# A change to a kernel

A Trainium2 kernel in raw Bass. Each change is traced through the code before it is run; then its result is given, and at the end why.

## The inputs

From the reference program:

~~~python
D_MODEL = 1024
BATCH = 1
SEQ = 256
DEPTH = 2
N_MIXERS = 2
N_CONV_LAYERS = (DEPTH + 1) // 2
N_ATTN_LAYERS = DEPTH // 2
D_FF = 2816
CONV_WIDTH = 3
HEAD_DIM = 64
N_Q_HEADS = D_MODEL // HEAD_DIM
N_KV_HEADS = 4
GROUP = N_Q_HEADS // N_KV_HEADS
WINDOW = 128
BLOCK = 128
ROPE_THETA = 10000.0
RMS_EPS = 1e-6
kernel_name = "hybrid_shortconv_swa_sink_macaron"
_drawn_inputs = setup_inputs
def setup_inputs(seed: int = 0) -> dict:
    key = jax.random.key(seed)
    ks = jax.random.split(key, 20)
    D, F = D_MODEL, D_FF
    qkv_w = (N_Q_HEADS + 2 * N_KV_HEADS) * HEAD_DIM
    def nrm(k, shape, fan_in):
        return jax.random.normal(k, shape, jnp.float32) * (fan_in ** -0.5)
    def gain(k, shape):
        return 1.0 + 0.05 * jax.random.normal(k, shape, jnp.float32)
    x = jax.random.normal(ks[0], (BATCH, SEQ, D), jnp.float32)
    positions = jnp.broadcast_to(jnp.arange(SEQ, dtype=jnp.int32)[None, :], (BATCH, SEQ))
    return {
        "x": x,
        "positions": positions,
        "ln_ff1": gain(ks[1], (DEPTH, D)),
        "w_ff1_in": nrm(ks[2], (DEPTH, D, 2 * F), D),
        "w_ff1_out": nrm(ks[3], (DEPTH, F, D), F),
        "ln_mix": gain(ks[4], (DEPTH, D)),
        "ln_ff2": gain(ks[5], (DEPTH, D)),
        "w_ff2_in": nrm(ks[6], (DEPTH, D, 2 * F), D),
        "w_ff2_out": nrm(ks[7], (DEPTH, F, D), F),
        "conv_w_in": nrm(ks[8], (N_CONV_LAYERS, D, 3 * D), D),
        "conv_kernel": nrm(ks[9], (N_CONV_LAYERS, CONV_WIDTH, D), CONV_WIDTH),
        "conv_w_out": nrm(ks[10], (N_CONV_LAYERS, D, D), D),
        "attn_w_qkv": nrm(ks[11], (N_ATTN_LAYERS, D, qkv_w), D),
        "attn_sinks": 0.5 * jax.random.normal(ks[12], (N_ATTN_LAYERS, N_Q_HEADS), jnp.float32),
        "attn_w_o": nrm(ks[13], (N_ATTN_LAYERS, N_Q_HEADS * HEAD_DIM, D), N_Q_HEADS * HEAD_DIM),
        "ln_final": gain(ks[14], (D,)),
    }
def setup_inputs(seed=0):
    import zlib
    import numpy as np
    out = dict(_drawn_inputs(seed))
    spreads = {}
    factors = {'attn_sinks': 8.0}
    for name, (base, spread) in spreads.items():
        noise = np.random.default_rng([zlib.crc32(name.encode()), seed]).standard_normal(out[name].shape)
        drawn = base * np.exp(spread * noise) if base else spread * noise
        out[name] = __import__('jax').numpy.asarray(drawn.astype(out[name].dtype))
    for name, factor in factors.items():
        out[name] = (out[name] * factor).astype(out[name].dtype)
    return out
~~~

## The kernel

This version passes the check below. Parts that the changes do not touch are left out, as marked.

~~~python
from contextlib import ExitStack
import math
import numpy as np
import concourse.bass as bass
from concourse import mybir
F32 = mybir.dt.float32
F32R = mybir.dt.float32r
I32 = mybir.dt.int32
ALU = mybir.AluOpType
ACT = mybir.ActivationFunctionType
AX = mybir.AxisListType
P = 128
D = 1024
SEQ = 256
NT = SEQ // P
KD = D // P
F = 2816
UNIT = 256
NJ = F // UNIT
W = 512
HALF = KD // 2
HD = 64
# ... lines 23 to 27 left out
FF, CONV, ATTN = "ff", "conv", "attn"
STAGES = [FF, CONV, FF, FF, ATTN, FF]
IN_UNITS = {FF: NJ, CONV: 3 * D // W, ATTN: (NQ + 2 * NKV) * HD // W}
OUT_UNITS = {FF: NJ, CONV: D // UNIT, ATTN: D // UNIT}
IN_BASE = [sum(IN_UNITS[k] for k in STAGES[:s]) for s in range(len(STAGES) + 1)]
OUT_BASE = [sum(OUT_UNITS[k] for k in STAGES[:s]) for s in range(len(STAGES) + 1)]
FF_INDEX = {0: 0, 2: 1, 3: 2, 5: 3}
WARM_UP = 18
PIECES = 4
# ... lines 37 to 41 left out
def two_pi_parts(count, bits):
    parts, rest = [], 2 * math.pi
# ... lines 44 to 57 left out
BATCH_LAST = [1, 5, 7, 11]
# ... lines 59 to 64 left out
def build(nc, x_in, positions, ln_ff1, w_ff1_in, w_ff1_out, ln_mix, ln_ff2, w_ff2_in, w_ff2_out,
# ... lines 66 to 70 left out
    with ExitStack() as ctx:
        def sb(name, shape, dt=F32):
            return ctx.enter_context(nc.sbuf_tensor(name, shape, dt))
        def sem(name):
            return ctx.enter_context(nc.semaphore(name))
        raw_in = sb("raw_in", [P, KD, W])
        raw_out = sb("raw_out", [P, 2, D])
        in_hi = sb("in_hi", [P, 2, KD, W], F32R)
        in_lo = sb("in_lo", [P, 2, KD, W], F32R)
        out_hi = sb("out_hi", [P, 2, 2, D], F32R)
        out_lo = sb("out_lo", [P, 2, 2, D], F32R)
        x = sb("x", [P, NT, D])
        xT_hi = sb("xT_hi", [P, KD, SEQ], F32R)
        xT_lo = sb("xT_lo", [P, KD, SEQ], F32R)
        hT_hi = sb("hT_hi", [P, 2, 2, SEQ], F32R)
        hT_lo = sb("hT_lo", [P, 2, 2, SEQ], F32R)
        y_hi = sb("y_hi", [P, KD, SEQ], F32R)
        y_lo = sb("y_lo", [P, KD, SEQ], F32R)
        pair = sb("pair", [P, 2, W])
# ... lines 90 to 95 stand in the diff
        sink = sb("sink", [P, NQ])
        neg_sink = sb("neg_sink", [P, NQ])
        freq = sb("freq", [P, HD // 2])
        pos_i = sb("pos_i", [P, NT], I32)
        pos_f = sb("pos_f", [P, NT])
        angle = sb("angle", [P, NT, HD // 2])
        turns = sb("turns", [P, NT, HD // 2])
        sin_t = sb("sin_t", [P, NT, HD // 2])
        cos_t = sb("cos_t", [P, NT, HD // 2])
# ... lines 105 to 110 stand in the diff
        neg_max = sb("neg_max", [P, NT, NQ])
        sink_arg = sb("sink_arg", [P, NT, NQ])
        sink_exp = sb("sink_exp", [P, NT, NQ])
        prob_sum = sb("prob_sum", [P, NT, NQ])
        denom = sb("denom", [P, NT, NQ])
# ... lines 116 to 121 stand in the diff
        z_tok = scratch[:, 1024:2048].rearrange("p (t n) -> p t n", t=NT)
        PAD = SEQ + 2
        z_feat = scratch[:, 2048:2048 + KD * PAD].rearrange("p (k n) -> p k n", k=KD)
        conv_at = 2048 + KD * PAD
        conv_buf = scratch[:, conv_at:conv_at + KD * SEQ].rearrange("p (k n) -> p k n", k=KD)
        q_tok = scratch[:, 0:1024].rearrange("p (t n) -> p t n", t=NT)
        kd_tok = scratch[:, 1024:2048].rearrange("p (t n) -> p t n", t=NT)
        o_tok = kd_tok
        v_tok = scratch[:, 2048:2560].rearrange("p (t n) -> p t n", t=NT)
# ... lines 131 to 134 left out
        fin = scratch[:, D:3 * D].rearrange("p (t n) -> p t n", t=NT)
        acc = [[ctx.enter_context(nc.psum_tensor(f"acc{t}{h}", [P, W], F32)) for h in range(2)] for t in range(NT)]
        proj = [ctx.enter_context(nc.psum_tensor(f"proj{t}", [P, W], F32)) for t in range(NT)]
        tp = [ctx.enter_context(nc.psum_tensor(f"tp{i}", [P, W], F32)) for i in range(2)]
# ... lines 139 to 143 left out
        x_landed = [sem(f"x_landed{t}") for t in range(NT)]
# ... lines 145 to 147 left out
        in_landed = [sem(f"in_landed{q}") for q in range(PIECES)]
        out_landed = [sem(f"out_landed{h}") for h in range(2)]
        in_hi_done = sem("in_hi_done")
        in_lo_done = sem("in_lo_done")
        out_hi_done = sem("out_hi_done")
        out_lo_done = sem("out_lo_done")
        proj_done = sem("proj_done")
# ... lines 155 to 159 left out
        gained = sem("gained")
        xT_hi_done = sem("xT_hi_done")
        xT_lo_done = sem("xT_lo_done")
        sq_ready = sem("sq_ready")
        mean_ready = sem("mean_ready")
# ... lines 165 to 170 stand in the diff
        ident_ready = sem("ident_ready")
        consts_ready = sem("consts_ready")
        cols_ps = sem("cols_ps")
        cols_ready = sem("cols_ready")
        vec_step = sem("vec_step")
# ... lines 176 to 208 left out
        def gain_of(m, half):
            layer, which = divmod(m, 3)
# ... lines 211 to 214 left out
        def _(sp):
            def load_in(u, s, col, up=None, pieces=range(PIECES)):
                src = w_in[s].rearrange("(k p) n -> p k n", p=P)
                for q in pieces:
                    if not isinstance(u, int) or u >= 1:
                        sp.wait_ge(in_lo_done, PIECES * (u - 1) + q + 1)
                    ks = slice(2 * q, 2 * q + 2)
                    if up is None:
                        sp.dma_start(raw_in[:, ks, :], src[:, ks, bass.ds(col, W)]).then_inc(in_landed[q], 32)
                    else:
                        for n, at in enumerate((col, up)):
                            sp.dma_start(raw_in[:, ks, n * UNIT:(n + 1) * UNIT],
                                         src[:, ks, bass.ds(at, UNIT)]).then_inc(in_landed[q], 16)
# ... lines 228 to 246 left out
            for s, kind in enumerate(STAGES):
# ... lines 248 to 266 left out
                else:
# ... lines 268 to 273 left out
                    load_out(o + 3, s, 3 * UNIT)
# ... lines 275 to 278 left out
            for half in range(2):
                part = slice(half * W, (half + 1) * W)
                sp.wait_ge(fin_ready, 2 + half + 1)
                sp.dma_start(out[0, P:2 * P, part], fin[:, 1, part]).then_inc(stored, 16)
            sp.wait_ge(stored, 16 * (NT + 1))
        @block.gpsimd
        def _(pool):
            pool.memset(ident[:, :], 0.0).then_inc(ident_ready, 1)
            pool.wait_ge(ident_ready, 1)
            pool.affine_select(out=ident[:, :], in_=ident[:, :], compare_op=ALU.not_equal, fill=1.0, base=0,
                               pattern=[[-1, P]], channel_multiplier=1).then_inc(ident_ready, 1)
# ... lines 290 to 295 stand in the diff
            pool.affine_select(out=band[:, :], in_=band[:, :], compare_op=ALU.is_ge, fill=NEG, base=P,
                               pattern=[[-1, 2 * P]], channel_multiplier=1).then_inc(consts_ready, 1)
            pool.memset(z_feat[:, :, 0:2], 0.0).then_inc(pads_ready, 1)
            def rope_sums(n):
# ... lines 300 to 310 left out
                for to in dsts:
                    pool.tensor_tensor(to[:, :, 0, :], a[:, :, 0, :], b[:, :, 1, :], ALU.subtract).then_inc(rope_out, 1)
                    pool.tensor_tensor(to[:, :, 1, :], a[:, :, 1, :], b[:, :, 0, :], ALU.add).then_inc(rope_out, 1)
            for m in range(len(STAGES) + 1):
                for t in range(NT):
                    i = 2 * m + t
                    pool.wait_ge(sq_ready, i + 1)
                    pool.tensor_scalar(mean_sq[:, i:i + 1], sq_sum[:, i:i + 1], 1.0 / D, EPS,
                                       ALU.mult, ALU.add).then_inc(mean_ready, 1)
# ... lines 320 to 325 stand in the diff
        @block.scalar
        def _(act):
            def split_in(u, slot, pieces):
                for q in pieces:
                    act.wait_ge(in_landed[q], 32 * (u + 1))
                    if q == 0 and (not isinstance(u, int) or u >= 2):
                        act.wait_ge(proj_done, 2 * (u - 1))
                    act.activation(in_hi[:, slot, 2 * q:2 * q + 2, :], raw_in[:, 2 * q:2 * q + 2, :],
                                   ACT.Copy).then_inc(in_hi_done, 1)
            def split_out(o, slot, halves=(0, 1)):
                for h in halves:
                    act.wait_ge(out_landed[h], 16 * (o + 1))
                    if h == 0 and (not isinstance(o, int) or o >= 2):
                        act.wait_ge(out_used, o - 1)
                    act.activation(out_hi[:, slot, h, :], raw_out[:, h, :], ACT.Copy).then_inc(out_hi_done, 1)
            def split_late_out(s, n, halves=(0, 1)):
                slot = (IN_BASE[s + 1] - 1) % 2
                for h in halves:
                    act.wait_ge(out_landed[h], 16 * (OUT_BASE[s] + n + 1))
                    if h == 0:
                        act.wait_ge(proj_done, 2 * IN_BASE[s + 1])
                    k = late_out_at(n, h)
                    act.activation(in_hi[:, slot, k:k + 2, :],
                                   raw_out[:, h, :].rearrange("p (k n) -> p k n", k=2), ACT.Copy).then_inc(out_hi_done, 1)
            def norm_hi(m, t):
                for half in range(2):
                    act.wait_ge(gained, 4 * m + 2 * t + half + 1)
                    act.activation(xT_hi[:, half * HALF:(half + 1) * HALF, t * P:(t + 1) * P],
                                   pair[:, half, :].rearrange("p (k n) -> p k n", k=HALF),
                                   ACT.Copy).then_inc(xT_hi_done, 1)
            def squares(m, t):
                if m == 0:
                    act.wait_ge(x_landed[t], 16)
                else:
                    act.wait_ge(x_ready, 4 * (m - 1) + 2 * t + 2)
                i = 2 * m + t
# ... lines 362 to 377 stand in the diff
                              g.rearrange("l (k p) -> (l k) p", p=P)).then_inc(rows_landed, 16)
            act.dma_start(rows[GAIN_ROWS:GAIN_ROWS + CONV_ROWS, :],
                          conv_kernel[0].rearrange("w (k p) -> (w k) p", p=P)).then_inc(rows_landed, 16)
            rstd_col = [None]
            split_in(0, 0, (0,))
            norm_hi(0, 0)
            split_in(0, 0, (1, 2, 3))
# ... lines 385 to 387 left out
            for s, kind in enumerate(STAGES):
                u, o, m = IN_BASE[s], OUT_BASE[s], s
                rstd_col[0] = rstd[:, 2 * m:2 * m + 2]
                next_u = IN_BASE[s + 1] if s + 1 < len(STAGES) else None
                if kind == FF:
                    c = NJ * FF_INDEX[s]
# ... lines 394 to 428 stand in the diff
                        if n == 0:
                            act.wait_ge(rstd_ready, 2 * m + t + 1)
                        if 1 <= n <= 2:
                            act.wait_ge(z_ready, 2 * (n - 1) + t + 1)
                        if n == 3:
                            act.wait_ge(b_ps, t + 1)
                        act.activation(c_tok[:, t, :], proj[t][:, :], ACT.Copy,
                                       scale=rstd_col[0][:, t:t + 1]).then_inc(c_ready, 1)
                    def z_to_features(half, t):
                        act.wait_ge(z_ps, 2 * half + t + 1)
                        act.activation(z_feat[:, half * HALF:(half + 1) * HALF, 2 + t * P:2 + (t + 1) * P],
                                       tp4[t], ACT.Copy).then_inc(z_feat_ready, 1)
                    def y_hi_conv(half, t):
                        act.wait_ge(y_f_ready, 2 * half + t + 1)
                        act.activation(y_hi[:, half * HALF:(half + 1) * HALF, t * P:(t + 1) * P],
                                       pair[:, t, :].rearrange("p (k n) -> p k n", k=HALF),
                                       ACT.Copy).then_inc(y_hi_done, 1)
# ... lines 446 to 475 left out
                else:
                    def v_rows(t):
                        act.wait_ge(proj_done, 2 * u + t + 1)
                        act.wait_ge(rstd_ready, 2 * m + t + 1)
                        act.activation(v_tok[:, t, :], proj[t][:, 256:512], ACT.Copy,
                                       scale=rstd_col[0][:, t:t + 1]).then_inc(v_ready, 1)
                    def qk_out(n):
                        act.wait_ge(qk_ps, n + 1)
                        t = n % 2
                        to = kT[:, :, t * P:(t + 1) * P] if n < 2 else \
                            qT[:, HALF * (n // 2 - 1):HALF * (n // 2), t * P:(t + 1) * P]
                        act.activation(to, tp4[t], ACT.Copy).then_inc(qkT_ready, 1)
# ... lines 488 to 500 left out
                    def probs_out(g):
# ... lines 502 to 504 left out
                        act.activation(pT[:, g % 2, :], pT_ps[g // 6][:, :], ACT.Copy).then_inc(probT_ready, 1)
                    def y_hi_attn(b):
                        act.wait_ge(o_ps_T, b + 1)
                        half, t = divmod(b, 2)
                        act.activation(y_hi[:, half * HALF:(half + 1) * HALF, t * P:(t + 1) * P],
                                       tp4[oT_ps[b]], ACT.Copy).then_inc(y_hi_done, 1)
# ... lines 511 to 572 left out
        def _(dve):
# ... lines 574 to 578 left out
            def split_in(u, slot, pieces):
                for q in pieces:
                    dve.wait_ge(in_hi_done, PIECES * u + q + 1)
                    dve.tensor_tensor(in_lo[:, slot, 2 * q:2 * q + 2, :], raw_in[:, 2 * q:2 * q + 2, :],
                                      in_hi[:, slot, 2 * q:2 * q + 2, :].bitcast(F32),
                                      ALU.subtract).then_inc(in_lo_done, 1)
            def split_out(o, slot, halves=(0, 1)):
                for h in halves:
                    dve.wait_ge(out_hi_done, 2 * o + h + 1)
                    dve.tensor_tensor(out_lo[:, slot, h, :], raw_out[:, h, :], out_hi[:, slot, h, :].bitcast(F32),
                                      ALU.subtract).then_inc(out_lo_done, 1)
            def split_late_out(s, n, halves=(0, 1)):
                slot = (IN_BASE[s + 1] - 1) % 2
                for h in halves:
                    dve.wait_ge(out_hi_done, 2 * (OUT_BASE[s] + n) + h + 1)
                    k = late_out_at(n, h)
                    dve.tensor_tensor(in_lo[:, slot, k:k + 2, :],
# ... lines 596 to 603 stand in the diff
                        dve.wait_ge(acc_half, FF_INDEX[m - 1] + 1)
# ... lines 605 to 610 stand in the diff
                norm_gain(m, t)
                norm_rest(m, t)
            def norm_gain(m, t):
                for half in range(2):
                    n = 4 * m + 2 * t + half
# ... lines 616 to 618 left out
                    dve.tensor_tensor(pair[:, half, :].rearrange("p (k n) -> p k n", k=HALF), tp4[half],
                                      gain_of(m, half), ALU.mult).then_inc(gained, 1)
            def norm_rest(m, t):
                for half in range(2):
                    n = 4 * m + 2 * t + half
                    ks, ts = slice(half * HALF, (half + 1) * HALF), slice(t * P, (t + 1) * P)
# ... lines 625 to 640 stand in the diff
                dve.wait_ge(pos_landed, 48)
                step(dve.tensor_copy(pos_f[:, :], pos_i[:, :]))
                for t in range(NT):
                    step(dve.tensor_scalar(angle[:, t, :], freq[:, :], pos_f[:, t:t + 1], None, ALU.mult))
                magic = 1.5 * 2.0 ** 23
                step(dve.tensor_scalar(turns[:, :, :], angle[:, :, :], 1.0 / (2 * math.pi), magic, ALU.mult, ALU.add))
                step(dve.tensor_scalar(turns[:, :, :], turns[:, :, :], -magic, None, ALU.add))
                for part in two_pi_parts(4, 8):
                    step(dve.scalar_tensor_tensor(out=angle[:, :, :], in0=turns[:, :, :], scalar=-part,
                                                  in1=angle[:, :, :], op0=ALU.mult, op1=ALU.add))
                top = 3.1415925
                step(dve.tensor_scalar(angle[:, :, :], angle[:, :, :], top, -top, ALU.min, ALU.max))
                step(dve.scalar_tensor_tensor(out=turns[:, :, :], in0=angle[:, :, :], scalar=-1.0,
                                              in1=angle[:, :, :], op0=ALU.mult, op1=ALU.max))
                dve.tensor_scalar(turns[:, :, :], turns[:, :, :], -1.0, math.pi / 2, ALU.mult, ALU.add).then_inc(trig_arg, 1)
                dve.tensor_scalar(neg_sink[:, :], sink[:, :], -1.0, None, ALU.mult).then_inc(vec_step, 1)
                steps[0] += 1
            rstd_col = [None]
            dve.wait_ge(cols_ps, 1)
            dve.tensor_copy(cols[:, :], proj[1][:, 0:GAIN_ROWS + CONV_ROWS]).then_inc(cols_ready, 1)
            dve.wait_ge(cols_ready, 1)
            norm_gain(0, 0)
            split_in(0, 0, (0,))
            norm_rest(0, 0)
            split_in(0, 0, (1, 2, 3))
            norm_lo(0, 1)
            for s, kind in enumerate(STAGES):
                u, o, m = IN_BASE[s], OUT_BASE[s], s
                rstd_col[0] = rstd[:, 2 * m:2 * m + 2]
# ... lines 670 to 703 stand in the diff
                        dve.wait_ge(c_ready, 2 * half + t + 1)
                        if half == 1:
                            dve.wait_ge(z_ps, t + 1)
                        dve.scalar_tensor_tensor(out=z_tok[:, t, :], in0=proj[t][:, :],
                                                 scalar=rstd_col[0][:, t:t + 1], in1=c_tok[:, t, :],
                                                 op0=ALU.mult, op1=ALU.mult).then_inc(z_ready, 1)
                    def taps(half):
                        dve.wait_ge(z_feat_ready, 2 * half + 2)
                        dve.wait_ge(pads_ready, 1)
                        for tap in range(3):
                            for n in range(HALF):
                                k = half * HALF + n
                                at = GAIN_ROWS + tap * KD + k
                                src, to = z_feat[:, k, tap:tap + SEQ], conv_buf[:, k, :]
                                if tap == 0:
                                    dve.tensor_scalar(to, src, cols[:, at:at + 1], None,
                                                      ALU.mult).then_inc(conv_step, 1)
                                else:
                                    dve.wait_ge(conv_step, half * 12 + (tap - 1) * HALF + n + 1)
                                    dve.scalar_tensor_tensor(out=to, in0=src, scalar=cols[:, at:at + 1], in1=to,
                                                             op0=ALU.mult, op1=ALU.add).then_inc(conv_step, 1)
                    def y_rows(half, t):
# ... lines 726 to 729 left out
                        dve.tensor_tensor(pair[:, t, :].rearrange("p (k n) -> p k n", k=HALF), tp4[t],
                                          conv_buf[:, half * HALF:(half + 1) * HALF, t * P:(t + 1) * P],
                                          ALU.mult).then_inc(y_f_ready, 1)
                    def y_lo_conv(half, t):
                        ks, ts = slice(half * HALF, (half + 1) * HALF), slice(t * P, (t + 1) * P)
                        dve.wait_ge(y_hi_done, 2 * half + t + 1)
                        dve.tensor_tensor(y_lo[:, ks, ts], pair[:, t, :].rearrange("p (k n) -> p k n", k=HALF),
                                          y_hi[:, ks, ts].bitcast(F32), ALU.subtract).then_inc(y_lo_done, 1)
# ... lines 738 to 765 left out
                else:
                    def rope_products(n):
                        unit, t = divmod(n, 2)
                        heads = NKV if unit == 0 else 8
                        dve.wait_ge(proj_done, 2 * (u + unit) + t + 1)
# ... lines 771 to 797 left out
                    def sink_args(b):
# ... lines 799 to 801 left out
                        dve.tensor_tensor(sink_arg[:, t, hs], neg_max[:, t, hs], neg_sink[:, hs],
                                          ALU.subtract).then_inc(sink_arg_ready, 1)
                    def normalise(b):
                        half, t = divmod(b, 2)
                        hs = slice(8 * half, 8 * half + 8)
                        last = BATCH_LAST[b]
                        dve.wait_ge(exp_done, exps_through(last))
# ... lines 809 to 814 left out
                        dve.wait_ge(pv_done, last + 1)
                        if b >= 2:
                            dve.wait_ge(o_ps_T, b - 1)
                        dve.tensor_tensor(o_tok[:, t, :].rearrange("p (h d) -> p h d", d=HD),
                                          o_ps[half][:, :].rearrange("p (h d) -> p h d", d=HD),
                                          inv_denom[:, t, hs].unsqueeze(2).to_broadcast([P, 8, HD]),
                                          ALU.mult).then_inc(o_ready, 1)
                    def y_lo_attn(b):
# ... lines 823 to 825 left out
                        dve.tensor_tensor(y_lo[:, ks, ts], tp4[oT_ps[b]], y_hi[:, ks, ts].bitcast(F32),
                                          ALU.subtract).then_inc(y_lo_done, 1)
                    dve.wait_ge(trig_ready, 2)
                    for t in range(NT):
                        dve.wait_ge(rstd_ready, 2 * m + t + 1)
                        for table in (cos_t, sin_t):
                            dve.tensor_scalar(table[:, t, :], table[:, t, :], rstd_col[0][:, t:t + 1], None,
                                              ALU.mult).then_inc(tables_ready, 1)
# ... lines 834 to 873 left out
                    split_late_out(s, 2, (1,))
                    mask_max(11)
                    sink_args(3)
                    split_late_out(s, 3)
# ... lines 878 to 884 stand in the diff
            for t in range(NT):
                i = 2 * len(STAGES) + t
                dve.wait_ge(rstd_ready, i + 1)
                for half in range(2):
                    part = slice(half * W, (half + 1) * W)
                    dve.scalar_tensor_tensor(out=fin[:, t, part], in0=x[:, t, part], scalar=rstd[:, i:i + 1],
                                             in1=g_fin[:, part], op0=ALU.mult, op1=ALU.mult).then_inc(fin_ready, 1)
        @block.tensor
        def _(pe):
            def project(m, u, t, slot, ks=range(KD), first=False, fresh=False):
                if 0 in ks and not first and not fresh:
                    pe.wait_ge(in_lo_done, PIECES * (u + 1))
                for k in ks:
                    if first and k % HALF == 0:
                        pe.wait_ge(xT_lo_done, 4 * m + 2 * t + k // HALF + 1)
                    if (fresh or first and t == 0) and k % 2 == 0:
                        pe.wait_ge(in_lo_done, PIECES * u + k // 2 + 1)
                    x_hi, x_lo = (a[:, k, t * P:(t + 1) * P] for a in (xT_hi, xT_lo))
                    pe.matmul(proj[t][:, :], x_hi, in_hi[:, slot, k, :], start=(k == 0), stop=False)
                    pe.matmul(proj[t][:, :], x_hi, in_lo[:, slot, k, :], start=False, stop=False)
                    last = pe.matmul(proj[t][:, :], x_lo, in_hi[:, slot, k, :], start=False, stop=(k == KD - 1))
                if KD - 1 in ks:
                    last.then_inc(proj_done, 1)
            def down(hi, lo, t, slot, kt, start, stop, passes=(0, 1, 2), late=None, halves=(0, 1)):
                w_hi, w_lo = (out_hi, out_lo) if late is None else (in_hi, in_lo)
                for n in passes:
                    a, w = ((hi, w_hi), (hi, w_lo), (lo, w_hi))[n]
                    for half in halves:
# ... lines 913 to 916 left out
                        last = pe.matmul(acc[t][half][:, :], a, part,
                                         start=(start and n == 0), stop=(stop and n == 2))
                return last
            def down_hidden(c, o, t, h_slot, slot, parts=range(6), start=False, stop=False, halves=(0, 1)):
                for part in parts:
                    kt, n = divmod(part, 3)
                    last = down(*(a[:, h_slot, kt, t * P:(t + 1) * P] for a in (hT_hi, hT_lo)), t, slot, kt,
                                start=(start and kt == 0), stop=(stop and kt == 1), passes=(n,), halves=halves)
                return last
            def down_mixed(s, n, o, t, kts=(0, 1)):
                mix, u_end = int(STAGES[s] == ATTN), IN_BASE[s + 1]
                pe.wait_ge(y_lo_done, 4 * mix + 2 * (n // 2) + t + 1)
                late, slot = (n, (u_end - 1) % 2) if n >= 2 else (None, (o + n) % 2)
                for kt in kts:
                    pe.wait_ge(out_lo_done, 2 * (o + n) + kt + 1)
                    last = down(*(a[:, 2 * n + kt, t * P:(t + 1) * P] for a in (y_hi, y_lo)), t, slot, kt,
                                start=(n == 0 and kt == 0), stop=(n == 3 and kt == 1), late=late)
                return last
            def transpose_x(m, t):
                for half in range(2):
# ... lines 937 to 939 left out
                        pe.wait_ge(x_ready, 4 * (m - 1) + 2 * t + half + 1)
                    if t == 1:
                        pe.wait_ge(gained, 4 * m + half + 1)
                    for n in range(HALF):
# ... lines 944 to 952 stand in the diff
                        last = pe.transpose(tp[0][:, kt * SEQ + t * P:kt * SEQ + (t + 1) * P],
                                            hid_buf[:, t, kt * P:(kt + 1) * P], ident[:, :])
                last.then_inc(hT_ps, 1)
            def transpose_rows(rows_of, bank, done):
# ... lines 957 to 963 stand in the diff
            pe.transpose(proj[1][:, 0:n_rows], rows[:, :], ident[0:n_rows, 0:n_rows]).then_inc(cols_ps, 1)
            for _ in range(WARM_UP):
                pe.transpose(acc[0][0][:, 0:P], ident[:, :], ident[:, :])
            for s, kind in enumerate(STAGES):
                u, o, m = IN_BASE[s], OUT_BASE[s], s
                last_stage = s + 1 == len(STAGES)
                project(m, u, 0, u % 2, range(0, HALF), first=True)
                transpose_x(m, 1)
                project(m, u, 0, u % 2, range(HALF, KD), first=True)
# ... lines 973 to 1006 stand in the diff
                    down_hidden(c + j, o + j, 0, (c + j) % 2, (o + j) % 2, stop=True).then_inc(acc_first, 1)
                    down_hidden(*before, 1, *slots, parts=range(2, 6)).then_inc(out_used, 1)
                    if not last_stage:
                        transpose_x(m + 1, 0)
                    for half in range(2):
                        last = down_hidden(c + j, o + j, 1, (c + j) % 2, (o + j) % 2, stop=True, halves=(half,))
                        if half == 0:
                            last.then_inc(acc_half, 1)
                    last.then_inc(out_used, 1)
                elif kind == CONV:
                    def unit(q, t, *free):
                        for semaphore, count in free:
                            pe.wait_ge(semaphore, count)
                        project(m, u + q, t, (u + q) % 2, fresh=(q == 1 and t == 0))
# ... lines 1021 to 1048 left out
                else:
# ... lines 1050 to 1062 left out
                    def score(g):
# ... lines 1064 to 1070 left out
                        for n, h in enumerate(heads):
                            ps = slice(HD * (h % 2), HD * (h % 2) + HD)
                            last = pe.matmul(scores[g // 6][g % 2][:, n * keys:(n + 1) * keys],
                                             qT[ps, h // 2, t * P:(t + 1) * P], kT[ps, h // 4, 0:keys],
                                             start=True, stop=True)
                        last.then_inc(scores_done, 1)
                    def transpose_probs(g):
# ... lines 1078 to 1082 left out
                        for n in range(HALF):
                            last = pe.transpose(pT_ps[g // 6][:, n * P:(n + 1) * P], pair[:, g % 2, n * P:(n + 1) * P], ident[:, :])
                        last.then_inc(probT_ps, 1)
                    def values(g):
# ... lines 1087 to 1093 left out
                        for n, h in enumerate(heads):
                            for b in range(blocks):
                                at = n * blocks + b
                                last = pe.matmul(o_ps[g // 6][:, (h % 8) * HD:(h % 8 + 1) * HD],
# ... lines 1098 to 1140 left out
                    for g in range(6, GROUPS):
# ... lines 1142 to 1146 left out
                        for n, t, kt in shares[g]:
                            last = down_mixed(s, n, o, t, (kt,))
# ... lines 1149 to 1189 left out
~~~

## The check

Each version is built for the chip and then run in the instruction-level simulator with its race detector on. The run must end, and the outputs must be finite and agree with the reference within bounds. A version can fail by a data race, a semaphore race, a deadlock, NaN or inf, wrong values, a read of memory that it has not written, or a refusal by the build. The simulator fills memory that was never written with NaN and refuses most reads of bytes that still belong to an earlier tile.

## Change 1, to the kernel above

~~~diff
--- before.py
+++ after.py
@@ -90,6 +90,7 @@
         gated = sb("gated", [P, 2 * W])
         scratch = sb("scratch", [P, 6656])
         ident = sb("ident", [P, P])
+        ones = sb("ones", [P, P])
         band = sb("band", [P, 2 * P])
         rows = sb("rows", [GAIN_ROWS + CONV_ROWS, P])
         cols = sb("cols", [P, GAIN_ROWS + CONV_ROWS])
@@ -105,6 +106,7 @@
         sq_sum = sb("sq_sum", [P, 2 * 7])
         mean_sq = sb("mean_sq", [P, 2 * 7])
         rstd = sb("rstd", [P, 2 * 7])
+        half_rstd = sb("half_rstd", [P, 2 * 7])
         minus_half = sb("minus_half", [P, 1])
         warm = sb("warm", [P, 1])
         row_max = sb("row_max", [P, NT, NQ])
@@ -116,6 +118,9 @@
         inv_denom = sb("inv_denom", [P, NT, NQ])
         silu_buf = gated[:, 0:W].rearrange("p (t n) -> p t n", t=NT)
         hid_buf = gated[:, W:2 * W].rearrange("p (t n) -> p t n", t=NT)
+        gate_f, hid_f = gated[:, 0:W], gated[:, W:2 * W]
+        rstd_row = pair[:, 0, :]
+        rstd_diag = pair[:, 1, 0:SEQ]
         rope_cos = gated[:, 0:W]
         rope_sin = gated[:, W:2 * W]
         c_tok = scratch[:, 0:1024].rearrange("p (t n) -> p t n", t=NT)
@@ -165,6 +170,13 @@
         rstd_ready = sem("rstd_ready")
         silu_done = sem("silu_done")
         h_ready = sem("h_ready")
+        half_ready = sem("half_ready")
+        diag_ready = sem("diag_ready")
+        rstd_row_ps = sem("rstd_row_ps")
+        rstd_row_ready = sem("rstd_row_ready")
+        gate_scaled = sem("gate_scaled")
+        silu_f_done = sem("silu_f_done")
+        hid_f_ready = sem("hid_f_ready")
         hT_ps = sem("hT_ps")
         hT_hi_done = sem("hT_hi_done")
         hT_lo_done = sem("hT_lo_done")
@@ -290,6 +302,7 @@
             pool.memset(minus_half[:, :], -0.5).then_inc(consts_ready, 1)
             pool.memset(band[:, :], 0.0).then_inc(consts_ready, 1)
             pool.wait_ge(consts_ready, 2)
+            pool.memset(ones[:, :], 1.0).then_inc(ident_ready, 1)
             pool.affine_select(out=band[:, :], in_=band[:, :], compare_op=ALU.is_ge, fill=NEG, base=-1,
                                pattern=[[1, 2 * P]], channel_multiplier=-1).then_inc(consts_ready, 1)
             pool.wait_ge(consts_ready, 3)
@@ -320,6 +333,10 @@
                     pool.wait_ge(mean_ready, i + 1)
                     pool.tensor_tensor(rstd[:, i:i + 1], mean_sq[:, i:i + 1], minus_half[:, :],
                                        ALU.pow).then_inc(rstd_ready, 1)
+                    if m < len(STAGES) and STAGES[m] == FF:
+                        pool.wait_ge(rstd_ready, i + 1)
+                        pool.tensor_scalar(half_rstd[:, i:i + 1], rstd[:, i:i + 1], 0.5, None,
+                                           ALU.mult).then_inc(half_ready, 1)
                 if m < len(STAGES) and STAGES[m] == ATTN:
                     for n in range(6):
                         rope_sums(n)
@@ -362,16 +379,22 @@
                 if i >= 1:
                     act.wait_ge(sq_ready, i)
                 act.activation(gated[:, :], x[:, t, :], ACT.Square, accum_out=sq_sum[:, i:i + 1]).then_inc(sq_ready, 1)
-            def silu(c, u, t, first_of=None):
+            def silu(u, t, m):
                 act.wait_ge(proj_done, 2 * u + t + 1)
-                if first_of is not None:
-                    act.wait_ge(rstd_ready, 2 * first_of + t + 1)
-                    act.wait_ge(sq_ready, 2 * first_of + 2)
+                act.wait_ge(rstd_ready, 2 * m + t + 1)
+                act.wait_ge(sq_ready, 2 * m + 2)
                 act.activation(silu_buf[:, t, :], proj[t][:, 0:UNIT], ACT.Silu,
                                scale=rstd_col[0][:, t:t + 1]).then_inc(silu_done, 1)
-            def hidden_hi(c, slot):
-                act.wait_ge(hT_ps, c + 1)
+            def hidden_hi(f, slot):
+                act.wait_ge(hT_ps, f + 1)
                 act.activation(hT_hi[:, slot, :, :].rearrange("p k n -> p (k n)"), tp[0][:, :],
+                               ACT.Copy).then_inc(hT_hi_done, 1)
+            def silu_f(n):
+                act.wait_ge(gate_scaled, n + 1)
+                act.activation(gate_f, gate_f, ACT.Silu).then_inc(silu_f_done, 1)
+            def hidden_f_hi(n, slot):
+                act.wait_ge(hid_f_ready, n + 1)
+                act.activation(hT_hi[:, slot, :, :].rearrange("p k n -> p (k n)"), hid_f,
                                ACT.Copy).then_inc(hT_hi_done, 1)
             for n, g in enumerate(gains):
                 act.dma_start(rows[n * 2 * KD:(n + 1) * 2 * KD, :],
@@ -394,35 +417,34 @@
                     if s > 0 and STAGES[s - 1] != FF:
                         act.wait_ge(out_used, o)
                     split_in(u + 1, (u + 1) % 2, (0, 1))
-                    silu(c, u, 0, m)
+                    silu(u, 0, m)
                     split_in(u + 1, (u + 1) % 2, (2, 3))
-                    silu(c, u, 1, m)
+                    silu(u, 1, m)
                     split_out(o, o % 2)
+                    f = FF_INDEX[s]
+                    n0 = (NJ - 1) * f - 1
+                    hidden_hi(f, c % 2)
                     if s == 0:
                         act.wait_ge(trig_arg, 1)
                         act.activation(sin_t[:, :, :], angle[:, :, :], ACT.Sin).then_inc(trig_ready, 1)
                         act.activation(cos_t[:, :, :], turns[:, :, :], ACT.Sin).then_inc(trig_ready, 1)
                     def middle(j, par):
-                        silu(c + j, u + j, 0)
-                        hidden_hi(c + j - 1, (c + par + 1) % 2)
-                        split_in(u + j + 1, (u + par + 1) % 2, (0, 1, 2))
-                        silu(c + j, u + j, 1)
-                        split_in(u + j + 1, (u + par + 1) % 2, (3,))
+                        split_in(u + j + 1, (u + par + 1) % 2, range(PIECES))
                         split_out(o + j, (o + par) % 2)
+                        silu_f(n0 + j)
+                        hidden_f_hi(n0 + j, (c + par) % 2)
                     middle(1, 1)
                     with act.Fori(0, LOOP_TURNS) as i:
                         for b in range(2):
                             middle(LOOP_FROM + 2 * i + b, b)
                     j = NJ - 1
-                    silu(c + j, u + j, 0)
-                    hidden_hi(c + j - 1, (c + j - 1) % 2)
                     split_out(o + j, (o + j) % 2)
                     if next_u:
-                        split_in(next_u, next_u % 2, (0,))
-                    silu(c + j, u + j, 1)
-                    hidden_hi(c + j, (c + j) % 2)
+                        split_in(next_u, next_u % 2, (0, 1))
+                    silu_f(n0 + j)
+                    hidden_f_hi(n0 + j, (c + j) % 2)
                     if next_u:
-                        split_in(next_u, next_u % 2, (1, 2, 3))
+                        split_in(next_u, next_u % 2, (2, 3))
                 elif kind == CONV:
                     def c_rows(n, q, t):
                         act.wait_ge(proj_done, 2 * (u + q) + t + 1)
@@ -596,8 +618,10 @@
                                       raw_out[:, h, :].rearrange("p (k n) -> p k n", k=2),
                                       in_hi[:, slot, k:k + 2, :].bitcast(F32),
                                       ALU.subtract).then_inc(out_lo_done, 1)
-            def residual(m, t, scale):
+            def residual(m, t):
                 for half in range(2):
+                    if t == 0 and half == 0 and STAGES[m - 1] == FF:
+                        dve.wait_ge(half_ready, 2 * (FF_INDEX[m - 1] + 1))
                     if t == 0:
                         dve.wait_ge(acc_first, m)
                     elif half == 0 and STAGES[m - 1] == FF:
@@ -605,6 +629,8 @@
                     else:
                         dve.wait_ge(out_used, OUT_BASE[m])
                     part = x[:, t, half * W:(half + 1) * W]
+                    i = 2 * (m - 1) + t
+                    scale = half_rstd[:, i:i + 1] if STAGES[m - 1] == FF else 1.0
                     dve.scalar_tensor_tensor(out=part, in0=acc[t][half][:, :], scalar=scale, in1=part,
                                              op0=ALU.mult, op1=ALU.add).then_inc(x_ready, 1)
             def norm_lo(m, t):
@@ -625,16 +651,35 @@
                     dve.wait_ge(xT_hi_done, n + 1)
                     dve.tensor_tensor(xT_lo[:, ks, ts], pair[:, half, :].rearrange("p (k n) -> p k n", k=HALF),
                                       xT_hi[:, ks, ts].bitcast(F32), ALU.subtract).then_inc(xT_lo_done, 1)
-            def hidden(c, t):
-                dve.wait_ge(silu_done, 2 * c + t + 1)
-                if not isinstance(c, int) or c >= 1:
-                    dve.wait_ge(hT_ps, c)
-                dve.scalar_tensor_tensor(out=hid_buf[:, t, :], in0=proj[t][:, UNIT:2 * UNIT],
-                                         scalar=rstd_col[0][:, t:t + 1], in1=silu_buf[:, t, :],
-                                         op0=ALU.mult, op1=ALU.mult).then_inc(h_ready, 1)
+            def hidden(f, t):
+                dve.wait_ge(silu_done, 2 * f + t + 1)
+                if f >= 1:
+                    dve.wait_ge(hT_ps, f)
+                dve.tensor_tensor(hid_buf[:, t, :], proj[t][:, UNIT:2 * UNIT], silu_buf[:, t, :],
+                                  ALU.mult).then_inc(h_ready, 1)
             def hidden_lo(c, slot):
                 dve.wait_ge(hT_hi_done, c + 1)
                 dve.tensor_tensor(hT_lo[:, slot, :, :].rearrange("p k n -> p (k n)"), tp[0][:, :],
+                                  hT_hi[:, slot, :, :].rearrange("p k n -> p (k n)").bitcast(F32),
+                                  ALU.subtract).then_inc(hT_lo_done, 1)
+            def rstd_to_row(f, m):
+                for t in range(NT):
+                    dve.tensor_scalar(rstd_diag[:, t * P:(t + 1) * P], ident[:, :], rstd[:, 2 * m + t:2 * m + t + 1],
+                                      None, ALU.mult).then_inc(diag_ready, 1)
+                dve.wait_ge(rstd_row_ps, f + 1)
+                dve.tensor_copy(rstd_row.rearrange("p (k n) -> p k n", k=2),
+                                tp[1][:, 0:SEQ].unsqueeze(1).to_broadcast([P, 2, SEQ])).then_inc(rstd_row_ready, 1)
+                dve.wait_ge(rstd_row_ready, f + 1)
+            def gate_f_scaled(u, n):
+                dve.wait_ge(proj_done, 2 * u + 1)
+                dve.tensor_tensor(gate_f, proj[0][:, :], rstd_row, ALU.mult).then_inc(gate_scaled, 1)
+            def hidden_f(u, n):
+                dve.wait_ge(proj_done, 2 * u + 2)
+                dve.wait_ge(silu_f_done, n + 1)
+                dve.tensor_tensor(hid_f, proj[1][:, :], gate_f, ALU.mult).then_inc(hid_f_ready, 1)
+            def hidden_f_lo(c, slot):
+                dve.wait_ge(hT_hi_done, c + 1)
+                dve.tensor_tensor(hT_lo[:, slot, :, :].rearrange("p k n -> p (k n)"), hid_f,
                                   hT_hi[:, slot, :, :].rearrange("p k n -> p (k n)").bitcast(F32),
                                   ALU.subtract).then_inc(hT_lo_done, 1)
             def rope_angles():
@@ -670,34 +715,36 @@
                 next_u = IN_BASE[s + 1] if s + 1 < len(STAGES) else None
                 if kind == FF:
                     c = NJ * FF_INDEX[s]
+                    f = FF_INDEX[s]
+                    n0 = (NJ - 1) * f - 1
                     split_in(u + 1, (u + 1) % 2, (0, 1))
-                    hidden(c, 0)
+                    hidden(f, 0)
                     split_in(u + 1, (u + 1) % 2, (2, 3))
-                    hidden(c, 1)
+                    hidden(f, 1)
                     split_out(o, o % 2)
+                    rstd_to_row(f, m)
+                    hidden_lo(c, c % 2)
                     if s == 0:
                         rope_angles()
                     def middle(j, par):
-                        hidden(c + j, 0)
-                        hidden_lo(c + j - 1, (c + par + 1) % 2)
-                        split_in(u + j + 1, (u + par + 1) % 2, (0, 1, 2))
-                        hidden(c + j, 1)
-                        split_in(u + j + 1, (u + par + 1) % 2, (3,))
+                        split_in(u + j + 1, (u + par + 1) % 2, range(PIECES))
                         split_out(o + j, (o + par) % 2)
+                        gate_f_scaled(u + j, n0 + j)
+                        hidden_f(u + j, n0 + j)
+                        hidden_f_lo(c + j, (c + par) % 2)
                     middle(1, 1)
                     with dve.Fori(0, LOOP_TURNS) as i:
                         for b in range(2):
                             middle(LOOP_FROM + 2 * i + b, b)
                     j = NJ - 1
-                    hidden(c + j, 0)
-                    hidden_lo(c + j - 1, (c + j - 1) % 2)
                     split_out(o + j, (o + j) % 2)
                     if next_u:
-                        split_in(next_u, next_u % 2, (0,))
-                    hidden(c + j, 1)
-                    hidden_lo(c + j, (c + j) % 2)
+                        split_in(next_u, next_u % 2, (0, 1))
+                    gate_f_scaled(u + j, n0 + j)
+                    hidden_f(u + j, n0 + j)
+                    hidden_f_lo(c + j, (c + j) % 2)
                     if next_u:
-                        split_in(next_u, next_u % 2, (1, 2, 3))
+                        split_in(next_u, next_u % 2, (2, 3))
                 elif kind == CONV:
                     def z_rows(half, q, t):
                         dve.wait_ge(proj_done, 2 * (u + q) + t + 1)
@@ -878,7 +925,7 @@
                     normalise(3)
                     y_lo_attn(3)
                 for t in range(NT):
-                    residual(m + 1, t, 0.5 if kind == FF else 1.0)
+                    residual(m + 1, t)
                     if s + 1 < len(STAGES):
                         norm_lo(m + 1, t)
             dve.wait_ge(g_fin_landed, 16)
@@ -944,9 +991,30 @@
                         k = half * HALF + n
                         last = pe.transpose(tp[half][:, n * P:(n + 1) * P], x[:, t, k * P:(k + 1) * P], ident[:, :])
                     last.then_inc(xT_ps, 1)
-            def transpose_hidden(c):
-                pe.wait_ge(h_ready, 2 * c + 2)
-                if not isinstance(c, int) or c >= 1:
+            def project_f(u, slot, which, cs=(0, 1), fresh=False):
+                if not fresh:
+                    pe.wait_ge(in_lo_done, PIECES * (u + 1))
+                for c in cs:
+                    cols_of = slice((2 * which + c) * P, (2 * which + c + 1) * P)
+                    to = proj[which][:, c * SEQ:(c + 1) * SEQ]
+                    for k in range(KD):
+                        if fresh and c == 0 and k % 2 == 0:
+                            pe.wait_ge(in_lo_done, PIECES * u + k // 2 + 1)
+                        w_hi, w_lo = (a[:, slot, k, cols_of] for a in (in_hi, in_lo))
+                        pe.matmul(to, w_hi, xT_hi[:, k, :], start=(k == 0), stop=False)
+                        pe.matmul(to, w_hi, xT_lo[:, k, :], start=False, stop=False)
+                        last = pe.matmul(to, w_lo, xT_hi[:, k, :], start=False, stop=(k == KD - 1))
+                if 1 in cs:
+                    last.then_inc(proj_done, 1)
+            def row_of_rstd(f):
+                pe.wait_ge(diag_ready, 2 * f + 2)
+                for t in range(NT):
+                    last = pe.matmul(tp[1][:, t * P:(t + 1) * P], ones[:, :], rstd_diag[:, t * P:(t + 1) * P],
+                                     start=True, stop=True)
+                last.then_inc(rstd_row_ps, 1)
+            def transpose_hidden(f, c):
+                pe.wait_ge(h_ready, 2 * f + 2)
+                if c >= 1:
                     pe.wait_ge(hT_lo_done, c)
                 for kt in range(2):
                     for t in range(NT):
@@ -957,7 +1025,7 @@
                 for n in range(HALF):
                     last = pe.transpose(tp[bank][:, n * P:(n + 1) * P], rows_of[:, n * P:(n + 1) * P], ident[:, :])
                 last.then_inc(done, 1)
-            pe.wait_ge(ident_ready, 2)
+            pe.wait_ge(ident_ready, 3)
             transpose_x(0, 0)
             pe.wait_ge(rows_landed, 16 * (len(gains) + 1))
             n_rows = GAIN_ROWS + CONV_ROWS
@@ -973,34 +1041,40 @@
                 project(m, u, 1, u % 2, first=True)
                 if kind == FF:
                     c = NJ * FF_INDEX[s]
-                    def middle(j, par, start=False):
-                        for t in range(NT):
-                            pe.wait_ge(h_ready, 2 * (c + j - 1) + t + 1)
-                            project(m, u + j, t, (u + par) % 2, fresh=(start and t == 0))
-                            if t == 0:
-                                transpose_hidden(c + j - 1)
+                    f = FF_INDEX[s]
+                    n0 = (NJ - 1) * f - 1
+                    def down_before(j, par, start=False):
                         pe.wait_ge(hT_lo_done, c + j)
                         pe.wait_ge(out_lo_done, 2 * (o + j))
                         for t in range(NT):
                             last = down_hidden(c + j - 1, o + j - 1, t, (c + par + 1) % 2, (o + par + 1) % 2, start=start)
                         last.then_inc(out_used, 1)
-                    middle(1, 1, start=True)
+                    def middle(j, par):
+                        pe.wait_ge(gate_scaled, n0 + j)
+                        project_f(u + j, (u + par) % 2, 0)
+                        pe.wait_ge(hid_f_ready, n0 + j)
+                        project_f(u + j, (u + par) % 2, 1)
+                        down_before(j, par)
+                    pe.wait_ge(h_ready, 2 * f + 1)
+                    project_f(u + 1, (u + 1) % 2, 0, (0,), fresh=True)
+                    transpose_hidden(f, c)
+                    row_of_rstd(f)
+                    project_f(u + 1, (u + 1) % 2, 0, (1,))
+                    project_f(u + 1, (u + 1) % 2, 1)
+                    down_before(1, 1, start=True)
                     with pe.Fori(0, LOOP_TURNS) as i:
                         for b in range(2):
                             middle(LOOP_FROM + 2 * i + b, b)
                     j = NJ - 1
-                    for t in range(NT):
-                        pe.wait_ge(h_ready, 2 * (c + j - 1) + t + 1)
-                        project(m, u + j, t, (u + j) % 2)
-                        if t == 0:
-                            transpose_hidden(c + j - 1)
+                    pe.wait_ge(gate_scaled, n0 + j)
+                    project_f(u + j, (u + j) % 2, 0)
+                    pe.wait_ge(hid_f_ready, n0 + j)
+                    project_f(u + j, (u + j) % 2, 1)
                     pe.wait_ge(hT_lo_done, c + j)
                     pe.wait_ge(out_lo_done, 2 * (o + j))
                     before = (c + j - 1, o + j - 1)
                     slots = ((c + j - 1) % 2, (o + j - 1) % 2)
-                    down_hidden(*before, 0, *slots, parts=range(0, 4))
-                    transpose_hidden(c + j)
-                    down_hidden(*before, 0, *slots, parts=range(4, 6))
+                    down_hidden(*before, 0, *slots)
                     down_hidden(*before, 1, *slots, parts=range(0, 2))
                     pe.wait_ge(hT_lo_done, c + j + 1)
                     pe.wait_ge(out_lo_done, 2 * (o + j + 1))
~~~

### Trace

1. The diff in order:
   - SBUF: adds `ones` [P,P] and `half_rstd` [P,14]; aliases `gate_f`/`hid_f` on `gated`, and `rstd_row`/`rstd_diag` on `pair`.
   - Seven new semaphores.
   - Pool: memset of `ones` (third `ident_ready`); `half_rstd` with `half_ready` in FF stages.
   - ACT: `silu` and `hidden_hi` serve unit 0 only; new `silu_f`, `hidden_f_hi`; FF order redone.
   - DVE: `residual` scales by `half_rstd`; `hidden` drops rstd; new `rstd_to_row`, `gate_f_scaled`, `hidden_f`, `hidden_f_lo`; FF order redone.
   - PE: new `project_f`, `row_of_rstd`; `transpose_hidden(f, c)`; `ident_ready` 3; FF order redone.

2. Algebra. Token scale r multiplies the up half linearly, so dropping it in `hidden` and `hidden_f` leaves acc short by r. `residual` supplies 0.5·r per token with `i = 2 * (m - 1) + t`, the rstd columns of the finished stage. Tokens are acc's partitions, so a [P,1] scalar is the right shape. The gate needs r inside Silu: unit 0 has `scale=rstd_col`, later units multiply by `rstd_row`. The values agree.

3. Layout. In `project_f`, the stationary [128 k, 128 features] and moving `xT_hi[:, k, :]` [128 k, 256] give features by tokens. `which`=1, `c`=1 takes columns 384:512, the second half of up, since `load_in` puts gate at 0:256 and up at 256:512. Column `c*SEQ + token` matches `hT_hi` viewed as `p (k n)` and `rstd_row` repeated twice. `ones.T @ rstd_diag` puts r[token] on every partition. The operand dtypes are paired F32R/F32R and F32/F32, and each output is at most one bank.

4. Does a second `start` in one bank damage a sum? `c=0` runs k 0..7 to its stop before `c=1` starts. The Trainium skill (PSUM) says `first_mm` clears bits of the bank and leaves data, so the finished 256 columns stay. The two matmuls of `row_of_rstd` are the same case.

5. Counts. `silu_done`, `h_ready` and `diag_ready` rise 2 per FF, and `hT_ps`, `rstd_row_ps` and `rstd_row_ready` 1; their waits use f. `hT_hi_done` and `hT_lo_done` rise 1 + 10 = 11 = NJ, so c+j holds. `gate_scaled`, `silu_f_done` and `hid_f_ready` rise 10 per FF. With `n0 = 10f - 1`: f=0, j=1 gives n=0 and wait 1; j=10 gives n=9 and wait 10; f=1, j=1 gives n=10. `proj_done` keeps two per unit, because the `(0,)` call increments nothing. `out_used` is 1 + 8 + 2 = 11. `half_ready` is 2 per FF, waited at 2(f+1).

6. Are `proj` banks rewritten under a reader? For unit 1, `h_ready` 2f+1 covers proj[0] (ACT's silu came before DVE's read), and 2f+2 inside `transpose_hidden` covers proj[1]. For j=2, f=0, `gate_scaled` ≥ 1 is the read of unit 1's gate and `hid_f_ready` ≥ 1 that of its up. At j=10 the waits are 9, unit 9. The next stage's `project(first=True)` waits on `xT_lo_done`, which DVE gives only after the last hidden. DVE reading proj[0] while PE fills proj[1] is two banks.

7. The aliases of `pair`. Does ACT still read `pair[:,1]` when DVE writes the diagonal? `norm_rest(m,1)` waited `xT_hi_done` through 4m+4, so ACT is finished. `rstd` needs both columns: `hidden(f,1)` waited `silu_done` 2f+2, behind `rstd_ready` on ACT. PE has read the diagonal before `rstd_row_ps`, which DVE awaits. DVE's own read of the copied row follows `wait_ge(rstd_row_ready, f + 1)`. The row is next overwritten by DVE in `norm_gain(m+1,0)`, after its last use.

8. tp banks. `tp[1]` was last read by `norm_gain(m,1)`, whose chain precedes `diag_ready`. `tp[0]` is rewritten only after `h_ready` 2f+2, past the same reads. `transpose_x(m+1,0)` follows `hT_lo_done` c+11, so the copy from tp[1] is over.

9. `gated`. `squares` fills all of it; silu waits `sq_ready` 2m+2. `hid_f` overlies `hid_buf`, which PE transposes: `hidden_lo` waits `hT_hi_done`, which ACT gives after `hT_ps`. `gate_f` for j+1 is written after `hidden_f` j awaited `silu_f_done`. `hid_f` for j+1 follows `hidden_f_lo` j, which awaited ACT's read of it. The next `squares` waits on `x_ready`, later on DVE. All ordered.

10. The hT slots. ACT writes slot (c+j)%2 after `hid_f_ready`, which follows `proj_done` of unit j's up. PE issued `down_before(j-1)`, the reader of unit j-2, before that projection, and the Trainium skill (TensorE) says MATMULs start and complete in program order. At j=3 the reader of unit 1 is `down_before(2)`, earlier on the queue.

11. Deadlock, opening: PE needs `h_ready` 2f+1 and pieces 0..3 of u+1; ACT and DVE split 0,1 then 2,3 around hidden(0) without waiting on that projection. DVE then does hidden(1), split_out and the diagonal, and waits `rstd_row_ps`; PE reaches `row_of_rstd` after needing `h_ready` 2f+2. ACT waits `hT_ps` meanwhile, which PE gives first.
   Middle, j=5: DVE splits u+6 (ACT needs `proj_done` 2(u+5), units through u+4) and o+5 (`out_used` o+4, from `down_before(4)`, which needs hT_lo c+4 from DVE's middle 3). PE's unit 5 needs splits made in DVE's middle 4. No cycle.
   Last: `split_out(o+10)` needs `out_used` o+9 from `down_before(9)`; next unit's pieces 0,1 need `proj_done` 2(u+10). The split order per stream is unchanged, so the load queue's pattern is kept.

12. Constants. DVE reads `ident` behind proj_done, hence behind PE's `ident_ready` 3; the same wait covers `ones` before its matmul. Pool reads `rstd` after `rstd_ready` i+1; no Pool operand is in PSUM.

13. Space, bytes per partition: the large buffers through `scratch` are 206,848; ident, ones, band, rows 2,560; cols about 288; rope, sink and position buffers 1,296; statistics 224; minus_half and warm 8; seven [NT,NQ] buffers 896. About 212,120 against about 212,800 (the skill's about 208 KiB after DMA scratch). It fits by some 700; GAIN_ROWS is taken as 48 from three gains, and alignment padding of the small tensors takes part of that.

14. No fault met. The riskiest new access is PE's rewriting of proj[0] in `middle`, closed by `pe.wait_ge(gate_scaled, n0 + j)`; next is the thin SBUF margin. The forecast is a pass, with the unprinted allocation padding as the residual doubt.

Verdict before the run: it passes the check (chance of passing: 85 in 100).

### Result

The version passed the check. It also gave the right result on a Trainium2 chip.

## Why change 1 passed

A near version deadlocked:

~~~text
DeadlockException: Deadlock detected!
simulate(): machine quiescent with 32 timeline(s) still parked — deadlock:
  core 0 I-1726: parked on SemWait { wait: SyncWait { sync_type: semaphore, id: 137, ant_name: Some("hT_hi_done"), wait_mode: sem_ge_imm, wait_value: Some(1), wait_reg: None }, receive_overhead_ns: 7 }
  core 0 I-3096: parked on SemWait { wait: SyncWait { sync_type: semaphore, id: 138, ant_name: Some("hT_lo_done"), wait_mode: sem_ge_imm, wait_value: Some(1), wait_reg: None }, receive_overhead_ns: 12 }
[cut]
~~~

From that version to this one:

~~~diff
--- before.py
+++ after.py
@@ -422,10 +422,11 @@
                     silu(u, 1, m)
                     split_out(o, o % 2)
+                    f = FF_INDEX[s]
+                    n0 = (NJ - 1) * f - 1
+                    hidden_hi(f, c % 2)
                     if s == 0:
                         act.wait_ge(trig_arg, 1)
                         act.activation(sin_t[:, :, :], angle[:, :, :], ACT.Sin).then_inc(trig_ready, 1)
                         act.activation(cos_t[:, :, :], turns[:, :, :], ACT.Sin).then_inc(trig_ready, 1)
-                    f = FF_INDEX[s]
-                    n0 = (NJ - 1) * f - 1
                     def middle(j, par):
                         split_in(u + j + 1, (u + par + 1) % 2, range(PIECES))
@@ -433,5 +434,4 @@
                         silu_f(n0 + j)
                         hidden_f_hi(n0 + j, (c + par) % 2)
-                    hidden_hi(f, c % 2)
                     middle(1, 1)
                     with act.Fori(0, LOOP_TURNS) as i:
~~~

The near version breaks in stage 0's opening, where ACT and DVE each wait for the other.

On DVE the change puts `hidden_lo(c, c % 2)` before `rope_angles()`. `hidden_lo` waits `hT_hi_done` at c + 1, which is 1 in stage 0. `rope_angles()` gives `trig_arg`. On ACT, `hidden_hi` gives `hT_hi_done`, and the `s == 0` block waits `trig_arg`. An engine's queue cannot pass its own wait, so ACT must issue `hidden_hi(f, c % 2)` before `act.wait_ge(trig_arg, 1)`. This version does. `hidden_hi` itself needs only `hT_ps` 1 from `transpose_hidden`, which waits for neither trig work nor `hT_hi_done`.

The near version keeps `hidden_hi` below the trig block. ACT stops at `trig_arg`, `hT_hi_done` stays 0, and DVE stops before `rope_angles()`. The message shows a wait for `hT_hi_done` 1 (I-1726), likely DVE's in `hidden_lo`, and one for `hT_lo_done` 1 (I-3096), likely PE's in `down_before(1, 1, start=True)`. ACT's wait is not among the printed lines, so that half comes from the code. The rule comes from the code: two in-order queues with crossed waits. The move of `hidden_hi` is the only order that differs.

The trace in hindsight. The forecast was right. Step 11 decided it, following the opening through `h_ready`, `rstd_row_ps` and `hT_ps`; yet it never set `act.wait_ge(trig_arg, 1)` against `rope_angles()`, the place in stage 0 where the near version deadlocks. Its finding of no cycle is therefore true but incomplete. Recounted: step 5's 10 increments per FF, 11 for `out_used`, and the n values; step 13's 206,848 and 212,120 bytes against about 212,800. Step 13 rested on a guess of 48 for GAIN_ROWS and on unprinted padding; the build settles that the kernel fits. The chip run settles that the result is right there.

To carry over. When a change moves a wait on one engine ahead of work that another engine waits for, set the two queues side by side in every stage, one-time blocks such as `if s == 0` included, and check that the producer of each wait is not itself behind a wait on the other whose own producer stands behind the first wait.
